# A change to a kernel

A Trainium2 kernel in raw Bass. Each change is traced through the code before it is run; then its result is given, and at the end why.

## The inputs

From the reference program:

~~~python
D_MODEL = 1024
BATCH = 1
SEQ = 1024
DEPTH = 1
D_MIX = D_MODEL
D_HGRN = D_MIX // 2
D_CONV = D_MIX - D_HGRN
HGRN_HEAD_DIM = 128
HGRN_HEADS = D_HGRN // HGRN_HEAD_DIM
CHUNK = 64
CONV_WIDTH = 31
CONV_PAD = CONV_WIDTH // 2
N_IN = 5 * D_HGRN + 2 * D_CONV
PEER_HEADS = 8
PEER_KEYS = 128
PEER_EXPERTS = PEER_KEYS * PEER_KEYS
PEER_TOPK = 16
PEER_DKEY = 256
PEER_HALF = PEER_DKEY // 2
PEER_BLOCK = 128
EPS = 1e-6
kernel_name = 'hgrn2_conformer_peer_hybrid_encoder'
_drawn_inputs = setup_inputs
def setup_inputs(seed: int = 0) -> dict:
    key = jax.random.key(seed)
    ks = jax.random.split(key, 24)
    nrm = jax.random.normal
    f32 = jnp.float32
    Dm = D_MODEL
    return {
        'x': nrm(ks[0], (BATCH, SEQ, Dm), f32),
        'c': nrm(ks[1], (BATCH, Dm), f32),
        'ada_w': nrm(ks[2], (DEPTH, Dm, 6 * Dm), f32) * (0.5 * Dm ** -0.5),
        'ada_b': nrm(ks[3], (DEPTH, 6 * Dm), f32) * 0.02,
        'norm_mix_g': 1.0 + 0.05 * nrm(ks[4], (DEPTH, Dm), f32),
        'w_in': nrm(ks[5], (DEPTH, Dm, N_IN), f32) * Dm ** -0.5,
        'lb_gamma_fwd': 0.1 * nrm(ks[6], (DEPTH + 1, D_HGRN), f32),
        'lb_gamma_bwd': 0.1 * nrm(ks[7], (DEPTH + 1, D_HGRN), f32),
        'hgrn_norm_g': 1.0 + 0.05 * nrm(ks[8], (DEPTH, D_HGRN), f32),
        'conv_w': nrm(ks[9], (DEPTH, CONV_WIDTH, D_CONV), f32) * CONV_WIDTH ** -0.5,
        'conv_b': 0.02 * nrm(ks[10], (DEPTH, D_CONV), f32),
        'conv_ln_g': 1.0 + 0.05 * nrm(ks[11], (DEPTH, D_CONV), f32),
        'conv_ln_b': 0.02 * nrm(ks[12], (DEPTH, D_CONV), f32),
        'w_out': nrm(ks[13], (DEPTH, D_MIX, Dm), f32) * D_MIX ** -0.5,
        'norm_ffn_g': 1.0 + 0.05 * nrm(ks[14], (DEPTH, Dm), f32),
        'peer_wq': nrm(ks[15], (DEPTH, Dm, PEER_HEADS * PEER_DKEY), f32) * Dm ** -0.5,
        'peer_keys1': nrm(ks[16], (DEPTH, PEER_KEYS, PEER_HALF), f32) * PEER_HALF ** -0.5,
        'peer_keys2': nrm(ks[17], (DEPTH, PEER_KEYS, PEER_HALF), f32) * PEER_HALF ** -0.5,
        'peer_u': nrm(ks[18], (DEPTH, PEER_EXPERTS, Dm), f32) * Dm ** -0.5,
        'peer_v': nrm(ks[19], (DEPTH, PEER_EXPERTS, Dm), f32),
        'final_ada_w': nrm(ks[20], (Dm, 2 * Dm), f32) * (0.5 * Dm ** -0.5),
        'final_ada_b': 0.02 * nrm(ks[21], (2 * Dm,), f32),
        'final_norm_g': 1.0 + 0.05 * nrm(ks[22], (Dm,), f32),
    }
def setup_inputs(seed=0):
    import zlib
    import numpy as np
    out = dict(_drawn_inputs(seed))
    spreads = {}
    factors = {'norm_mix_g': 2.798,
     'lb_gamma_fwd': 8.0,
     'lb_gamma_bwd': 8.0,
     'hgrn_norm_g': 3.813,
     'conv_b': 16.163,
     'conv_ln_g': 11.946,
     'conv_ln_b': 29.683,
     'norm_ffn_g': 3.073}
    for name, (base, spread) in spreads.items():
        noise = np.random.default_rng([zlib.crc32(name.encode()), seed]).standard_normal(out[name].shape)
        drawn = base * np.exp(spread * noise) if base else spread * noise
        out[name] = __import__('jax').numpy.asarray(drawn.astype(out[name].dtype))
    for name, factor in factors.items():
        out[name] = (out[name] * factor).astype(out[name].dtype)
    return out
~~~

## The kernel

This version passes the check below. Parts that the changes do not touch are left out, as marked.

~~~python
from contextlib import ExitStack
import numpy as np
import concourse.bass as bass
from concourse import mybir
F32 = mybir.dt.float32
BF16 = mybir.dt.bfloat16
F32R = mybir.dt.float32r
U32 = mybir.dt.uint32
I32 = mybir.dt.int32
ALU = mybir.AluOpType
ACT = mybir.ActivationFunctionType
AX = mybir.AxisListType
P = 128
T = 1024
D = 1024
DC = D // P
HALF = 512
HEADS = 4
CHUNK = 64
NCH = T // CHUNK
# ... lines 21 to 31 left out
KEYS = 128
TOPK = 16
NB = T // P
WT = 32
# ... lines 36 to 45 left out
KB = 1024
BASE = 16512
R0 = BASE
F0 = BASE + 128 * KB
# ... lines 50 to 85 left out
def step1(nc, m, io, sem):
    at = m.at
# ... lines 88 to 97 left out
    with ctx:
        ps_mod = ctx.enter_context(nc.psum_tensor("s1_mod", [P, 2 * DC], F32))
        ps_ss = ctx.enter_context(nc.psum_tensor("s1_ss", [P, T], F32))
# ... lines 101 to 105 left out
        w_in, w_rounded = [sem(f"s1_w_in{s}") for s in range(2)], sem("s1_w_r")
# ... lines 107 to 150 left out
        def _(pe):
            for k in range(DC):
                pe.wait_ge(sq_ready, k + 1)
                for h in range(2):
                    mm = pe.matmul(ps_ss[:, h * HALF:(h + 1) * HALF], m.ones[:, :],
                                   sq[:, k % 2, h * HALF:(h + 1) * HALF], start=(k == 0), stop=(k == DC - 1))
                mm.then_inc(sq_used, 1)
# ... lines 158 to 166 left out
        def _(dve):
# ... lines 168 to 212 left out
            for k in range(DC):
                dve.wait_ge(xn_ready, k + 1)
                dve.tensor_scalar(x[:, k, :], x[:, k, :], m.mods[:, 1, k:k + 1],
                                  m.mods[:, 0, k:k + 1], ALU.mult, ALU.add).then_inc(y_ready, 1)
                if 2 <= k < DC - LO_POOL + 2:
                    remainder(k - 2)
class Weights:
# ... lines 220 to 229 left out
    def load(self, sp, pair, s, src):
        sp.wait_ge(self.split, pair * 2 + s + 1)
        sp.dma_start(self.raw[s][:, :, :], src).then_inc(self.arrived[s], 16)
    def round(self, act, pair, s):
        act.wait_ge(self.arrived[s], pair * 16 + 16)
        act.wait_ge(self.used, pair * 2 + s + 1)
        act.activation(self.hi[s][:, :, :], self.raw[s][:, :, :], ACT.Copy).then_inc(self.rounded, 1)
# ... lines 237 to 242 left out
def project(pe, out, w_hi, w_lo, x_hi, x_lo, ks=range(DC)):
    for k in ks:
# ... lines 245 to 248 left out
        for h in range(2):
            c = slice(h * HALF, (h + 1) * HALF)
            mm = pe.matmul(out[:, c], w_lo[:, k, :], x_hi[:, h, k, :], start=False, stop=(k == DC - 1))
# ... lines 252 to 258 left out
def step2(nc, m, io, sem):
    at, col = m.at, m.col
# ... lines 261 to 276 left out
    with ctx:
        w = Weights(m, sem, "s2w", f + 30 * KB)
        ps = [ctx.enter_context(nc.psum_tensor(f"s2_ps{s}", [P, T], F32)) for s in range(2)]
        ps_mu = ctx.enter_context(nc.psum_tensor("s2_mu", [P, T], F32))
        ps_var = ctx.enter_context(nc.psum_tensor("s2_var", [P, T], F32))
# ... lines 282 to 285 left out
        ada_used, prod_ready, prod_used, vec_ready, mod_ready = (
            sem(f"s2_{n}") for n in ("adau", "pr", "pu", "vec", "mod"))
# ... lines 288 to 309 left out
        def _(act):
# ... lines 311 to 325 left out
            def take(n):
                act.wait_ge(w.used, H0 + n + 3)
                src = ps[n % 2][:, :]
# ... lines 329 to 393 left out
        def _(pe):
# ... lines 395 to 411 left out
            for c in range(CONV_C):
                pe.wait_ge(conv_done, c + 1)
                for h in range(2):
                    mm = pe.matmul(ps_mu[:, h * HALF:(h + 1) * HALF], m.ones[:, :],
                                   acc[:, c, h * HALF:(h + 1) * HALF], start=(c == 0), stop=(c == CONV_C - 1))
            mm.then_inc(mu_ready, 1)
            for c in range(CONV_C):
                pe.wait_ge(sq_ready, c + 1)
                for h in range(2):
                    mm = pe.matmul(ps_var[:, h * HALF:(h + 1) * HALF], m.ones[:, :],
                                   sq[c % 2][:, h * HALF:(h + 1) * HALF], start=(c == 0), stop=(c == CONV_C - 1))
                mm.then_inc(sq_used, 1)
            pe.drain().then_inc(var_ready, 1)
            pe.wait_ge(vec_ready, 1)
            for v in range(6):
                for c in range(DC):
                    mm = pe.matmul(ps_mu[:, v * DC + c:v * DC + c + 1], vec[:, v, c * P:(c + 1) * P], m.ones[:, 0:1],
# ... lines 429 to 431 left out
        def _(dve):
# ... lines 433 to 436 left out
            with dve.Fori(0, CONV_C) as c:
# ... lines 438 to 441 left out
                dve.tensor_tensor(hp[:, PAD:PAD + T], ps[1][:, :], sig[:, :], ALU.mult).then_inc(glu_done, 1)
# ... lines 443 to 458 left out
            for c in range(CONV_C):
                dve.tensor_tensor(acc[:, c, :], acc[:, c, :], r[:, :], ALU.mult).then_inc(xr, 1)
# ... lines 461 to 467 left out
def step3(nc, m, io, sem):
    at = m.at
# ... lines 470 to 487 left out
    with ctx:
        w = Weights(m, sem, "s3w", e + 33 * KB)
        ps = [ctx.enter_context(nc.psum_tensor(f"s3_ps{s}", [P, T], F32)) for s in range(2)]
        po = ctx.enter_context(nc.psum_tensor("s3_po", [P, T], F32))
        pm = [ctx.enter_context(nc.psum_tensor(f"s3_pm{s}", [P, HALF], F32)) for s in range(2)]
# ... lines 493 to 506 left out
        inv, root, done, stored = sem("s3_inv"), sem("s3_root"), sem("s3_done"), sem("s3_stored")
# ... lines 508 to 513 left out
        def place(part, d, odd, i):
            first = odd if d == 0 else 1 - odd
# ... lines 516 to 553 left out
        def _(pe):
            def project_part(kind, h, ks):
# ... lines 556 to 560 left out
                mm = project(pe, ps[n % 2], w.hi[n % 2], w.lo[n % 2], m.hn_hi, m.hn_lo, ks)
                if DC - 1 in ks:
                    mm.then_inc(w.used, 1)
# ... lines 564 to 566 left out
            def recurrence(h):
                count = [0, 0]
                def batch(i, make):
# ... lines 570 to 573 left out
                    for j in range(4):
                        mm = make(pm[b][:, j * P:(j + 1) * P], j)
                    mm.then_inc(pm_ready[b], 1)
# ... lines 577 to 580 left out
                for b in range(NB):
                    mm = pe.transpose(po[:, b * P:(b + 1) * P], vT[:, b * P:(b + 1) * P], m.ident[:, :])
                mm.then_inc(v_turned, 1)
# ... lines 584 to 588 left out
                for d in range(2):
                    pe.wait_ge(factors[d], h + 1)
                    for half in range(2):
                        def scores(out, j):
                            c = (4 * half + j) * P
                            for quad in range(4):
                                rows, t0, t1 = allowed(quad, d)
                                mm = pe.matmul(out[rows, t0:t1], kr[d][:, c + 32 * quad:c + 32 * quad + 32],
# ... lines 597 to 613 left out
                for b in range(NB):
# ... lines 615 to 617 left out
                    for n in (2 * b, 2 * b + 1):
                        t = slice(n * CHUNK, (n + 1) * CHUNK)
                        pe.matmul(po[:, t], state[0][:, n, :], qe[0][:, t], start=False, stop=False)
                        mm = pe.matmul(po[:, t], state[1][:, NCH - 1 - n, :], qe[1][:, t], start=False, stop=(n % 2 == 1))
                mm.then_inc(o_ready, 1)
# ... lines 623 to 640 left out
        def _(act):
# ... lines 642 to 672 left out
            def gate(h):
                n = tile_of("g", h)
                act.wait_ge(w.used, n + 3)
                if h:
                    act.wait_ge(done, h)
# ... lines 678 to 681 left out
            def power(h, d):
                act.wait_ge(prep[d], h + 1)
                last = CHUNK - 1 if d == 0 else 0
# ... lines 685 to 700 left out
            for made in (*k_ready, q_ready, v_ready):
                act.sem_inc(made, 1)
# ... lines 703 to 705 left out
            for h in range(HEADS):
# ... lines 707 to 722 left out
                if h:
                    act.wait_ge(done, h)
# ... lines 725 to 730 left out
                if not nxt:
                    act.wait_ge(w.used, NT + 2)
                    for i, k in enumerate(FROM_DRAM):
                        act.wait_ge(w.arrived[i % 2], 16 * (NT // 2 + i // 2 + 2))
                        act.activation(m.hn_hi[:, :, k, :], two(raw[i % 2]), ACT.Copy).then_inc(mix_hi, 1)
# ... lines 736 to 745 left out
            act.wait_ge(done, HEADS)
            act.activation(m.hn_hi[:, :, HEADS - 1, :], two(o[:, :]), ACT.Copy).then_inc(mix_hi, 1)
            act.wait_ge(stored, 16 * (HEADS - 1))
        @block.vector
        def _(dve):
            chunks = lambda ap: ap.rearrange("p (n c) -> p n c", c=CHUNK)
            def prepare(h):
                for d in range(2):
                    mid, last = (CHUNK // 2 - 1, CHUNK - 1) if d == 0 else (CHUNK // 2, 0)
# ... lines 755 to 769 left out
            def finish(h):
# ... lines 771 to 778 left out
                dve.drain().then_inc(done, 1)
            prepare(0)
            for h in range(HEADS):
                dve.wait_ge(q_ready, h + 1)
                for d in range(2):
                    dve.wait_ge(ku_power[d], h + 1)
                    dve.tensor_tensor(ku[d][:, :], ku[d][:, :], kk[d][:, :], ALU.mult).then_inc(ku_ready[d], 1)
# ... lines 786 to 801 left out
                for part in range(4):
                    for odd in range(2):
                        dve.wait_ge(pm_ready[odd], 9 * h + 5 + part)
# ... lines 805 to 813 left out
                    for odd in range(2):
                        dve.drain().then_inc(pm_used[odd], 1)
# ... lines 816 to 827 left out
def step4(nc, m, io, sem):
    at = m.at
# ... lines 830 to 834 left out
    with ctx:
        w = Weights(m, sem, "s4w", F0 + 48 * KB)
        ps = [ctx.enter_context(nc.psum_tensor(f"s4_ps{s}", [P, T], F32)) for s in range(2)]
        ps_ss = ctx.enter_context(nc.psum_tensor("s4_ss", [P, T], F32))
# ... lines 839 to 843 left out
        def _(sp):
            for k in range(DC):
# ... lines 846 to 848 left out
                sp.dma_start(x[:, k % 2, :], io["xT"][k]).then_inc(x_in[k % 2], 16)
# ... lines 850 to 856 left out
        def _(act):
# ... lines 858 to 865 left out
            for k in range(DC):
# ... lines 867 to 870 left out
                act.activation(m.hn_hi[:, :, k, :], two(h1[:, k, :]), ACT.Copy).then_inc(y_hi, 1)
# ... lines 872 to 881 left out
        def _(pe):
            def sums(k):
                pe.wait_ge(sq_ready, k + 1)
                for h in range(2):
                    mm = pe.matmul(ps_ss[:, h * HALF:(h + 1) * HALF], m.ones[:, :],
                                   sq[:, k % 2, h * HALF:(h + 1) * HALF], start=(k == 0), stop=(k == DC - 1))
                mm.then_inc(sq_used, 1)
# ... lines 889 to 899 left out
        def _(dve):
            for k in range(DC):
                dve.wait_ge(w.used, k + 3)
                dve.wait_ge(x_in[k % 2], 16 * (k // 2 + 1))
                dve.scalar_tensor_tensor(h1[:, k, :], ps[k % 2][:, :], m.mods[:, 2, k:k + 1], x[:, k % 2, :],
                                         ALU.mult, ALU.add).then_inc(h1_ready, 1)
# ... lines 906 to 911 left out
            for k in range(DC):
                dve.tensor_tensor(h1[:, k, :], h1[:, k, :], r[:, :], ALU.mult).then_inc(xn_ready, 1)
# ... lines 914 to 916 left out
def step5(nc, m, io, sem):
    at = m.at
# ... lines 919 to 921 left out
    with ctx:
        w = Weights(m, sem, "s5w", F0 + 16 * KB)
        ps = [ctx.enter_context(nc.psum_tensor(f"s5_ps{s}", [P, T], F32)) for s in range(2)]
        pk = [ctx.enter_context(nc.psum_tensor(f"s5_pk{s}", [P, T], F32)) for s in range(2)]
# ... lines 926 to 938 left out
        def scores(pe, h, s):
            pe.wait_ge(q_ready, h * 2 + s + 3)
            pe.wait_ge(sc_taken, h * 2 + s + 1)
            for b in range(NB):
                mm = pe.matmul(pk[s][:, b * P:(b + 1) * P], q[s][:, b * P:(b + 1) * P], m.keysT[:, s, :],
                               start=True, stop=True)
            mm.then_inc(sc_made, 1)
# ... lines 946 to 958 left out
        def _(act):
            def query(h, s, again=True):
# ... lines 961 to 963 left out
                act.activation(q[s][:, :], ps[s][:, :], ACT.Copy).then_inc(q_ready, 1)
# ... lines 965 to 1001 left out
class Picks:
# ... lines 1003 to 1026 left out
    def next8(self, dve, h, sc):
# ... lines 1028 to 1032 left out
        dve.tensor_tensor(self.cand[:, :, :], self.val[:, 2 * h, :].unsqueeze(2).broadcast_to([P, TOPK, TOPK]),
                          self.val[:, 2 * h + 1, :].unsqueeze(1).broadcast_to([P, TOPK, TOPK]), ALU.add)
# ... lines 1035 to 1044 left out
        dve.max_index(self.place[:, h, 8:16], self.best[:, h, 8:16], flat[1])
        dve.drain()
SPARSE = 4
RANKED = (0, 1, 4, 5, 2, 6, 3, 7)
DENSE = (4, 5, 6, 7)
RING = 8
SIDE = 2
# ... lines 1052 to 1066 stand in the diff
    return [(a, r) for a in range(len(DENSE)) for r in range(16) if hot_tile(a, r) == n]
def rank_steps(n):
    i, at = divmod(n, RANK_TILES)
    if i >= len(RANKED) - 2:
        return []
    return [(i + 2, x) for x in range(32) if x * RANK_TILES // 32 == at]
# ... lines 1073 to 1091 stand in the diff
    eq = at("s6_eq", [P, P, TOPK], BF16, R0 + 116 * KB)
    wb = [at(f"s6_wb{s}", [P, KEYS, WT], F32, F0 + 16 * KB * s) for s in range(2)]
    hot2 = [at(f"s6_hot2{s}", [P, 4, KEYS, 2], BF16, F0 + 32 * KB + 8 * KB * s) for s in range(2)]
    hotw = [[at(f"s6_hotw{s}{x}", [P, 4, KEYS, 2], BF16, F0 + (34 + 8 * s + 2 * x) * KB) for x in range(3)] for s in range(2)]
    hot1 = at("s6_hot1", [P, 4, KEYS, 2], BF16, F0 + 48 * KB)
    gst = [at(f"s6_gst{s}", [P, HALF], F32, F0 + 50 * KB + 2 * KB * s) for s in range(2)]
# ... lines 1098 to 1106 stand in the diff
        t = at(f"s6_{name}", shape, dt, end)
        end += -(-int(np.prod(shape[1:])) * (2 if dt == BF16 else 4) // 32) * 32
        return t
    end = R0 + 120 * KB
    keyf = small("keyf", [P, 2 * PH, TOPK], BF16)
    half = [small(f"half{s}", [P, P], U32) for s in range(2)]
    halff = [small(f"halff{s}", [P, P], BF16) for s in range(2)]
# ... lines 1114 to 1116 left out
    share = [small(f"share{b}", [P, P]) for b in range(SPARSE)]
    row = [small(f"row{b}", [P, P], U32) for b in range(SPARSE)]
    assert end <= R0 + 128 * KB
    end = F0 + 54 * KB
    dot = [small(f"dot{b}", [P, P]) for b in range(SPARSE)]
    diag = [small(f"diag{s}", [P, P]) for s in range(4)]
    iota2 = small("iota2", [P, KEYS, 2], BF16)
# ... lines 1124 to 1126 left out
    assert end <= F0 + 64 * KB
    ctx = ExitStack()
    with ctx:
        pu = ctx.enter_context(nc.psum_tensor("s6_pu", [P, 2, HALF], F32))
        pw = ctx.enter_context(nc.psum_tensor("s6_pw", [P, 2, HALF], F32))
        ph = ctx.enter_context(nc.psum_tensor("s6_ph", [P, D], F32))
        py = ctx.enter_context(nc.psum_tensor("s6_py", [P, D], F32))
        landed = [sem(f"s6_landed{s}") for s in range(RING + SIDE)]
        taken, side_done = sem("s6_taken"), sem("s6_side_done")
        row_ready, ranked = sem("s6_row_ready"), sem("s6_ranked")
# ... lines 1137 to 1139 left out
        gelu_dot, coef_ready, diag_ready = sem("s6_gelu_dot"), sem("s6_coef_ready"), sem("s6_diag_ready")
        y_taken, y_turned, y_out = sem("s6_y_taken"), sem("s6_y_turned"), sem("s6_y_out")
        u_in = [sem(f"s6_u_in{s}") for s in range(UR)]
        hn_ready, u_done, gelu_done = sem("s6_hn_ready"), sem("s6_u_done"), sem("s6_gelu_done")
        g_stored = [sem(f"s6_g_stored{s}") for s in range(2)]
        w_stored = [sem(f"s6_w_stored{s}") for s in range(2)]
        hot_ready = sem("s6_hot_ready")
# ... lines 1147 to 1165 stand in the diff
                if n >= UR:
                    sp.wait_ge(u_done, n - UR + 1)
                sp.dma_start(ut[n % UR][:, :, :], io["u_tiles"][n]).then_inc(u_in[n % UR], 16)
                if n % RANK_TILES == 0 and n // RANK_TILES < len(RANKED) - 2:
                    i = n // RANK_TILES
                    if i:
                        sp.wait_ge(sc_used, i)
                    sp.dma_start(sc[:, :, :], m.scores[RANKED[i + 2]]).then_inc(sc_in, 16)
            def load_w(g):
# ... lines 1175 to 1204 stand in the diff
        def _(pool):
            def gather(s, kind, b, j):
                pool.indirect_dma_start(out=slot[s][:, :], out_offset=None, in_=io[kind],
                                        in_offset=bass.IndirectOffsetOnAxis(ap=row[b][:, j:j + 1], axis=0))\
                    .then_inc(landed[s], 16)
            def fetch(i):
# ... lines 1211 to 1213 left out
                if i >= RING:
                    pool.wait_ge(taken, i - RING + 1)
                gather(i % RING, kind, b, j)
            def fetch_side(j):
                if j >= SIDE:
                    pool.wait_ge(side_done, j - SIDE + 1)
                gather(RING + j % SIDE, "v", 0, j)
            pool.wait_ge(h_turned, SPARSE)
            asked = 0
            for n in range(KEYS):
# ... lines 1224 to 1232 left out
        def _(pe):
            def turn_h(b, out):
                t = slice(b * P, (b + 1) * P)
                for k in range(DC):
                    d = slice(k * P, (k + 1) * P)
                    pe.matmul(out[:, d], m.hn_hi[:, 0, k, t], m.turn[:, :], start=True, stop=False)
                    mm = pe.matmul(out[:, d], m.hn_lo[:, 0, k, t], m.turn[:, :], start=False, stop=True)
                mm.then_inc(h_turned, 1)
            def u_tile(n):
                pe.wait_ge(u_in[n % UR], 16 * (n // UR + 1))
                if n >= 2:
                    pe.wait_ge(gelu_done, n - 1)
                for k in range(DC):
                    mm = pe.matmul(pu[:, n % 2, :], ut[n % UR][:, k, :], hn[:, k, :],
                                   start=(k == 0), stop=(k == DC - 1))
                mm.then_inc(u_done, 1)
# ... lines 1249 to 1251 left out
            def turn_picks(a):
                unit = UNITS * a
                open_unit(unit)
                pe.wait_ge(ranked, a + 1)
                for v in range(3):
                    mm = pe.transpose(pw[:, unit % 2, v * P:(v + 1) * P], pick[:, v, :], m.ident[:, :])
                mm.then_inc(pw_full[unit % 2], 1)
            def place_batch(a, r):
                n = 16 * a + r
                pe.wait_ge(hot_ready, n + 1)
                for h in range(2):
                    unit = UNITS * a + 1 + 2 * r + h
                    open_unit(unit)
                    for j in range(4):
                        q, t = 2 * h + j // 2, j % 2
                        for x in range(3):
                            mm = pe.matmul(pw[:, unit % 2, j * P:(j + 1) * P], hot2[n % 2][:, q, :, t],
                                           hotw[n % 2][x][:, q, :, t], start=(x == 0), stop=(x == 2))
                    mm.then_inc(pw_full[unit % 2], 1)
            def add_side(j):
# ... lines 1272 to 1274 left out
                for h in range(2):
                    c = slice(h * HALF, (h + 1) * HALF)
                    mm = pe.matmul(py[:, c], diag[j % 4][:, :], slot[s][:, c], start=(j == 0), stop=(j == P - 1))
                mm.then_inc(side_done, 1)
            turn_h(3, pu[:, :, :].rearrange("p a t -> p (a t)"))
            turn_h(2, pw[:, :, :].rearrange("p a t -> p (a t)"))
            turn_h(1, py)
            turn_h(0, ph)
            pe.wait_ge(h_kept, 3)
            pe.wait_ge(hn_ready, 1)
            for n in range(KEYS):
                u_tile(n)
                for a in range(len(DENSE)):
                    if n == HOT_AT[a] - 2:
                        turn_picks(a)
                for a, r in hot_batches(n - 2):
                    place_batch(a, r)
# ... lines 1292 to 1326 stand in the diff
                mm.then_inc(y_turned, 1)
        @block.scalar
        def _(act):
            def gelu_tile(n):
                act.wait_ge(u_done, n + 1)
                if n >= 2:
                    act.wait_ge(g_stored[n % 2], 16 * (n // 2))
                act.activation(gst[n % 2][:, :], pu[:, n % 2, :], ACT.Gelu).then_inc(gelu_done, 1)
                act.wait_ge(gelu_done, n + 1)
                act.dma_start(m.g[n], gst[n % 2][:, :]).then_inc(g_stored[n % 2], 16)
            def softmax(i):
                b = RANKED[i]
                act.wait_ge(ex_in, i + 1)
                w = share[b][:, :] if b < SPARSE else pick[:, 2, :]
                act.activation(w, w, ACT.Exp).then_inc(ex_out, 1)
            def evacuate(a, r):
# ... lines 1343 to 1346 left out
                for h in range(2):
# ... lines 1348 to 1350 left out
                    act.activation(wb[chunk % 2][:, :, t:t + 4].rearrange("p k t -> p t k"),
                                   pw[:, unit % 2, :].rearrange("p (t k) -> p t k", t=4), ACT.Copy)\
# ... lines 1353 to 1358 left out
            def gelu_rows(b):
                act.wait_ge(taken, number["u", b, P - 1] + 1)
                act.activation(dot[b][:, :], dot[b][:, :], ACT.Gelu).then_inc(gelu_dot, 1)
            def diagonal(j):
                if j == 0:
                    act.wait_ge(coef_ready, 1)
# ... lines 1365 to 1403 stand in the diff
                    o = act.activation(m.y[:, 0, 4 * h:4 * h + 4, b * P:(b + 1) * P],
                                       (pw if h else pu)[:, b % 2, :].rearrange("p (k t) -> p k t", t=P), ACT.Copy)
                o.then_inc(y_out, 1)
            for s in range(2):
                act.wait_ge(w_stored[s], 16 * (HALF // WT) // 2)
                act.wait_ge(g_stored[s], 16 * KEYS // 2)
            act.wait_ge(y_out, SPARSE)
        @block.vector
        def _(dve):
            eq4 = eq[:, :, :].rearrange("p (h j) a -> p h j a", h=PH)
            def weights(i):
                b = RANKED[i]
                return (share[b][:, :] if b < SPARSE else pick[:, 2, :]).rearrange("p (h j) -> p h j", h=PH)
# ... lines 1417 to 1437 left out
            def normalise(i):
# ... lines 1439 to 1444 left out
                if RANKED[i] in DENSE:
                    dve.drain().then_inc(ranked, 1)
                else:
                    dve.drain()
            def rows(i):
                dve.scalar_tensor_tensor(row[RANKED[i]][:, :], pick[:, 0, :], float(KEYS), pick[:, 1, :],
                                         ALU.mult, ALU.add).then_inc(row_ready, 1)
# ... lines 1452 to 1496 left out
            def coefficients(b):
                dve.wait_ge(gelu_dot, b + 1)
                dve.tensor_tensor(dot[b][:, :], dot[b][:, :], share[b][:, :], ALU.mult)
# ... lines 1500 to 1503 left out
            def sparse(i):
                kind, b, j = wanted(i)
                s = slot[i % RING][:, :]
                if kind == "u":
                    if j == 0:
                        if b == 0:
                            dve.wait_ge(h_turned, SPARSE)
                        else:
                            dve.wait_ge(h_kept, 3)
                            dve.wait_ge(taken, number["u", b - 1, P - 1] + 1)
                            dve.tensor_copy(ph[:, :], hB[:, b, :])
                            dve.drain()
                    dve.wait_ge(landed[i % RING], 16 * (i // RING + 1))
# ... lines 1517 to 1549 stand in the diff
            for t in range(2):
                dve.tensor_copy(iota2[:, :, t], m.iota[:, :])
            dve.drain()
            for x in range(24, 32):
                ranking(0, x)
            for x in range(24, 32):
                ranking(1, x)
            done = 0
# ... lines 1558 to 1564 stand in the diff
                        sparse(done)
                        done += 1
                for a in range(len(DENSE)):
                    if n == HOT_AT[a] - 1:
                        take_picks(a)
                for a, r in hot_batches(n):
# ... lines 1571 to 1594 stand in the diff
    sq = at("s8_sq", [P, 2, T], F32, R0)
    r = at("s8_r", [P, T], F32, R0 + 8 * KB)
    ctx = ExitStack()
    with ctx:
        ps_ss = ctx.enter_context(nc.psum_tensor("s8_ss", [P, T], F32))
        h2_ready, sq_ready, sq_used, ss_ready, inv, root, xn_ready, done, stored = (
            sem(f"s8_{n}") for n in ("h2", "sqr", "squ", "ss", "inv", "root", "xn", "done", "st"))
        block = ctx.enter_context(nc.Block())
        @block.sync
        def _(sp):
            for k in range(DC):
                sp.wait_ge(done, k + 1)
                sp.dma_start(two(io["out"][k]), y[:, :, k, :]).then_inc(stored, 16)
            sp.wait_ge(stored, 16 * DC)
        @block.scalar
        def _(act):
# ... lines 1611 to 1617 left out
            for k in range(DC):
                act.wait_ge(xn_ready, k + 1)
                act.activation(y[:, :, k, :], y[:, :, k, :], ACT.Identity, scale=m.mods[:, 7, k:k + 1],
                               bias=m.mods[:, 6, k:k + 1]).then_inc(done, 1)
        @block.tensor
        def _(pe):
            for k in range(DC):
                pe.wait_ge(sq_ready, k + 1)
                for h in range(2):
                    mm = pe.matmul(ps_ss[:, h * HALF:(h + 1) * HALF], m.ones[:, :],
                                   sq[:, k % 2, h * HALF:(h + 1) * HALF], start=(k == 0), stop=(k == DC - 1))
                mm.then_inc(sq_used, 1)
            pe.drain().then_inc(ss_ready, 1)
        @block.vector
        def _(dve):
            for k in range(DC):
                dve.scalar_tensor_tensor(y[:, :, k, :], y[:, :, k, :], m.mods[:, 5, k:k + 1], two(h1[:, k, :]), ALU.mult,
                                         ALU.add).then_inc(h2_ready, 1)
# ... lines 1636 to 1640 left out
            for k in range(DC):
                dve.tensor_tensor(y[:, :, k, :], y[:, :, k, :], two(r[:, :]), ALU.mult).then_inc(xn_ready, 1)
STEPS = (step1, step2, step3, step4, step5, step6, step8)
def encoder_layer(nc, io, out, steps=7, scratch="Internal"):
    m = Mem()
    m.at = lambda name, shape, dt, off: nc.alloc_sbuf_tensor_at(name, shape, dt, offset=off)
# ... lines 1647 to 1680 left out
    for n, step in enumerate((constants,) + STEPS[:steps]):
        sems = []
        def sem(name):
            sems.append(nc.alloc_semaphore(name))
            return sems[-1]
        step(nc, m, io if n < 7 else {**io, "out": out}, sem)
        nc.clear_and_free_semaphores(sems)
        nc.all_engine_barrier()
def kernel(**inputs):
# ... lines 1690 to 1693 left out
    io = {k: nc.dram_tensor(f"in_{k}", v.shape, mybir.dt.from_np(v.dtype), kind="ExternalInput").ap()
# ... lines 1695 to 1700 left out
def layouts(inputs):
    a = {k: np.asarray(v) for k, v in inputs.items()}
    chunks = lambda v: v.reshape(-1, P).T
    def tiles(w):
        return w.reshape(DC, P, -1, P).transpose(2, 1, 0, 3)
    w = tiles(a["w_in"][0])
    q, ff, fb, i, g, ca, cg = (4 * n for n in range(7))
    order = [x for c in range(CONV_C) for x in (cg + c, ca + c)]
    first = {"ff": ff, "fb": fb, "q": q, "v": i, "g": g}
    order += [first[kind] + h for kind, h in HEAD_TILES]
    mods = np.concatenate([a["ada_w"][0], a["final_ada_w"]], axis=1)
    cols = np.concatenate(
        [chunks(a["ada_b"][0]), chunks(a["final_ada_b"]), chunks(a["norm_mix_g"][0]), chunks(a["norm_ffn_g"][0]),
# ... lines 1714 to 1716 left out
         a["conv_w"][0].T.reshape(CONV_C, P, CONV_W).transpose(1, 0, 2).reshape(P, -1)], axis=1)
    out = {
        "xT": a["x"][0].T.reshape(DC, P, T),
        "cols": cols,
        "ada": mods.reshape(DC, P, 8, D).transpose(2, 1, 0, 3),
        "w_in": w[order],
        "w_out": tiles(a["w_out"][0]),
        "wq": tiles(a["peer_wq"][0]),
        "keysT": np.stack([a["peer_keys1"][0].T, a["peer_keys2"][0].T], axis=1),
# ... lines 1726 to 1731 stand in the diff
~~~

## The check

Each version is built for the chip and then run in the instruction-level simulator with its race detector on. The run must end, and the outputs must be finite and agree with the reference within bounds. A version can fail by a data race, a semaphore race, a deadlock, NaN or inf, wrong values, a read of memory that it has not written, or a refusal by the build. The simulator fills memory that was never written with NaN and refuses most reads of bytes that still belong to an earlier tile.

## Change 1, to the kernel above

~~~diff
--- before.py
+++ after.py
@@ -1052,15 +1052,13 @@
 def wanted(m):
     if m < SPARSE * P:
         return "u", m // P, m % P
-    i, odd = divmod(m - SPARSE * P, 2)
-    if i < P:
-        return "v", 1 + odd, i
-    return "v", 3, m - 6 * P
+    i, b = divmod(m - SPARSE * P, 3)
+    return "v", 1 + b, i
 SPARSE_OPS = 7 * P
 RANK_TILES = 16
 HOT_AT = (20, 44, 68, 98)
 HOT_TILES = 21
-SIDE_AT, SIDE_TILES = 34, 64
+SIDE_AT, SIDE_TILES = 30, 93
 def hot_tile(a, r):
     return HOT_AT[a] + r * HOT_TILES // 16
 def hot_batches(n):
@@ -1073,19 +1071,18 @@
 def sparse_by(n):
     done = 0
     for t in range(n + 1):
-        hot = any(a <= t < a + HOT_TILES for a in HOT_AT)
-        busy = SIDE_AT <= t <= SIDE_AT + SIDE_TILES
-        done += 5 if t < HOT_AT[0] else 3 if t < SIDE_AT else (4 if hot else 6) if busy else 2 if hot else 4
+        ranks, hot = bool(rank_steps(t)), bool(hot_batches(t))
+        done += (3 if hot else 5) if ranks else 5 if hot else 7
     return done
 def side_tile(j):
     return SIDE_AT + j * SIDE_TILES // P
 def step6(nc, m, io, sem):
     at = m.at
-    GT = 4
-    NG = KEYS // GT
     UR = 4
     VR = 8
-    CR = 2 * GT
+    CR = 8
+    GR = 6
+    WG = 8
     slot = [at(f"s6_slot{s}", [P, D], F32, (R0, R0 + 32 * KB, F0 + 64 * KB)[s // 4] + 4 * KB * (s % 4)) for s in range(RING + SIDE)]
     hB = at("s6_hB", [P, SPARSE, D], F32, R0 + 80 * KB)
     sc = at("s6_sc", [P, 2 * PH, KEYS], F32, R0 + 96 * KB)
@@ -1098,9 +1095,9 @@
     ut = [at(f"s6_ut{s}", [P, DC, P], F32, R0 + 64 * KB + 4 * KB * s) for s in range(UR)]
     hn = at("s6_hn", [P, DC, HALF], F32, R0 + 16 * KB)
     ct = at("s6_ct", [P, CR, HALF], F32, R0 + 48 * KB)
-    vt = [at(f"s6_vt{s}", [P, GT, 2 * P], F32, F0 + 4 * KB * s) for s in range(VR)]
-    gr = [at(f"s6_gr{s}", [P, 2, HALF], F32, R0 + 96 * KB + 4 * KB * s) for s in range(2)]
-    wr = [at(f"s6_wr{s}", [P, HALF // WT, GT, WT], F32, F0 + 32 * KB + 8 * KB * s) for s in range(2)]
+    vt = [at(f"s6_vt{s}", [P, D], F32, F0 + 4 * KB * s) for s in range(VR)]
+    gr = [at(f"s6_gr{s}", [P, 2, HALF], F32, (R0 + 96 * KB if s < 2 else R0 + 8 * KB) + 4 * KB * s) for s in range(GR)]
+    wr = [at(f"s6_wr{s}", [P, HALF // WT, WG, WT], F32, (R0 + 104 * KB, F0 + 32 * KB)[s]) for s in range(2)]
     end = 0
     def small(name, shape, dt=F32):
         nonlocal end
@@ -1147,19 +1144,18 @@
         pw_full = [sem(f"s6_pw_full{s}") for s in range(2)]
         pw_free = [sem(f"s6_pw_free{s}") for s in range(2)]
         v_in = [sem(f"s6_v_in{s}") for s in range(VR)]
-        g_in = [sem(f"s6_g_in{s}") for s in range(2)]
+        g_in = [sem(f"s6_g_in{s}") for s in range(GR)]
         w_in = [sem(f"s6_w_in{s}") for s in range(2)]
         product = sem("s6_product")
-        made, added, kept = sem("s6_made"), sem("s6_added"), sem("s6_kept")
+        v_done, made, kept = sem("s6_v_done"), sem("s6_made"), sem("s6_kept")
         h1_in = sem("s6_h1_in")
         block = ctx.enter_context(nc.Block())
         w4 = m.w.rearrange("c p (k t) -> p c k t", t=WT)
-        NV = 4 * NG
         UNITS = 33
         number = {wanted(i): i for i in range(SPARSE_OPS)}
         UNTIL_V = sparse_by(KEYS - 1)
-        def by_slot(s):
-            return min(SPARSE_OPS, UNTIL_V + (s + 1) * 8 // 5)
+        def sparse_by_v(n):
+            return min(SPARSE_OPS, UNTIL_V + -(-(n + 1) * (SPARSE_OPS - UNTIL_V) // (KEYS - 2)))
         @block.sync
         def _(sp):
             for n in range(KEYS):
@@ -1175,30 +1171,39 @@
                 if g == 0:
                     for s in range(2):
                         sp.wait_ge(w_stored[s], 16 * (HALF // WT) // 2)
-                if g >= 2:
-                    sp.wait_ge(product, GT * (g - 1))
-                sp.dma_start(wr[g % 2][:, :, :, :], w4[:, :, GT * g:GT * g + GT, :]).then_inc(w_in[g % 2], 16)
+                    sp.wait_ge(ranked, len(DENSE))
+                elif g >= 2:
+                    sp.wait_ge(product, WG * (g - 1))
+                sp.dma_start(wr[g % 2][:, :, :, :], w4[:, :, WG * g:WG * g + WG, :]).then_inc(w_in[g % 2], 16)
             def load_g(p):
                 for s in range(2):
                     sp.wait_ge(g_stored[s], 16 * (p + 1))
-                if p < 2:
+                if p == 0:
                     sp.wait_ge(sc_used, len(RANKED) - 2)
-                else:
-                    sp.wait_ge(product, 2 * (p - 1))
-                sp.dma_start(gr[p % 2][:, :, :], m.g[2 * p:2 * p + 2].rearrange("a p t -> p a t")).then_inc(g_in[p % 2], 16)
-            load_w(0)
+                elif p == 2:
+                    sp.wait_ge(u_done, KEYS)
+                elif p >= GR:
+                    sp.wait_ge(product, 2 * (p - GR + 1))
+                sp.dma_start(gr[p % GR][:, :, :], m.g[2 * p:2 * p + 2].rearrange("a p t -> p a t")).then_inc(g_in[p % GR], 16)
+            def load_v(n):
+                if n >= VR:
+                    sp.wait_ge(v_done, n - VR + 1)
+                sp.dma_start(vt[n % VR][:, :], io["v"][n * P:(n + 1) * P, :]).then_inc(v_in[n % VR], 16)
             load_g(0)
             load_g(1)
-            for q in range(NV):
-                g, cp = divmod(q, 4)
-                if q >= VR:
-                    sp.wait_ge(made, 2 * (q - VR) + 2)
-                sp.dma_start(vt[q % VR][:, :, :], io["v_tiles"][g][cp]).then_inc(v_in[q % VR], 16)
-                if cp == 3 and g + 1 < NG:
-                    load_w(g + 1)
-                if q % 2 == 1 and 5 <= q < 4 * NG:
-                    load_g(q // 2)
-            sp.wait_ge(made, 8 * NG)
+            load_w(0)
+            for n in range(VR):
+                load_v(n)
+            for p in range(2, GR):
+                load_g(p)
+            load_w(1)
+            for n in range(KEYS - VR):
+                load_v(n + VR)
+                if n % 2 == 0 and n // 2 + GR < KEYS // 2:
+                    load_g(n // 2 + GR)
+                if n % WG == 3 and n // WG + 2 < KEYS // WG:
+                    load_w(n // WG + 2)
+            sp.wait_ge(v_done, KEYS)
             sp.dma_start(m.h1_back[:, :, :], m.h1.rearrange("k p t -> p k t")).then_inc(h1_in, 16)
             sp.wait_ge(h1_in, 16)
         @block.gpsimd
@@ -1292,35 +1297,35 @@
                 for j in range(P):
                     if side_tile(j) == n:
                         add_side(j)
-            pe.wait_ge(gelu_done, KEYS)
+            def bank(c):
+                return (pw[:, 0, :], pw[:, 1, :], pu[:, 0, :], pu[:, 1, :], py[:, 0:HALF], py[:, HALF:D],
+                        ph[:, 0:HALF], ph[:, HALF:D])[c]
             for s in range(2):
                 pe.wait_ge(pw_free[s], UNITS * len(DENSE) // 2)
-            for g in range(NG):
-                for c in range(8):
-                    q = 4 * g + c // 2
-                    pe.wait_ge(v_in[q % VR], 16 * (q // VR + 1))
-                    if c < 2:
-                        out = pw[:, c, :]
-                    else:
-                        s = 6 * g + c - 2
-                        out = pu[:, s % 2, :]
-                        if s >= 2:
-                            pe.wait_ge(added, s - 1)
-                    d = slice(c % 2 * P, c % 2 * P + P)
-                    for t in range(GT):
-                        if c == 0:
-                            pe.wait_ge(product, GT * g + t + 1)
-                        e = (GT * g + t) % CR
-                        first = t == 0 and (c >= 2 or g == 0)
-                        last = t == GT - 1 and (c >= 2 or g == NG - 1)
-                        mm = pe.matmul(out, vt[q % VR][:, t, d], ct[:, e, :], start=first, stop=last)
-                    mm.then_inc(made, 1)
-            pe.wait_ge(added, 6 * NG)
-            pe.wait_ge(kept, 2)
+            for n in range(KEYS):
+                pe.wait_ge(v_in[n % VR], 16 * (n // VR + 1))
+                pe.wait_ge(product, n + 1)
+                for c in range(DC):
+                    if n == 0:
+                        if c == 2:
+                            pe.wait_ge(gelu_done, KEYS)
+                        elif c == 4:
+                            pe.wait_ge(y_taken, 1)
+                        elif c == 6:
+                            pe.wait_ge(taken, number["u", SPARSE - 1, P - 1] + 1)
+                    mm = pe.matmul(bank(c), vt[n % VR][:, c * P:(c + 1) * P], ct[:, n % CR, :],
+                                   start=(n == 0), stop=(n == KEYS - 1))
+                    if n == KEYS - 1:
+                        mm.then_inc(made, 1)
+                if n < KEYS - 1:
+                    mm.then_inc(v_done, 1)
+            pe.drain().then_inc(v_done, 1)
+            pe.wait_ge(kept, DC)
             for b in range(SPARSE):
-                pe.wait_ge(y_taken, b + 1)
-                if b:
-                    pe.wait_ge(y_out, b)
+                if b == 1:
+                    pe.wait_ge(taken, SPARSE_OPS)
+                if b >= 2:
+                    pe.wait_ge(y_out, b - 1)
                 for k in range(DC):
                     out = (pu if k < 4 else pw)[:, b % 2, k % 4 * P:(k % 4 + 1) * P]
                     mm = pe.transpose(out, hB[:, b, k * P:(k + 1) * P], m.ident[:, :])
@@ -1365,39 +1370,38 @@
                 if j >= 4:
                     act.wait_ge(side_done, j - 3)
                 act.activation(diag[j % 4][:, :], m.ident[:, :], ACT.Copy, scale=dot[0][:, j:j + 1]).then_inc(diag_ready, 1)
-            def take_y(b):
-                if b == 0:
-                    act.wait_ge(side_done, P)
-                else:
-                    act.wait_ge(taken, number["v", b, P - 1] + 1)
-                act.activation(hB[:, b, :], (ph if b == 2 else py)[:, :], ACT.Copy).then_inc(y_taken, 1)
+            def take_y():
+                act.wait_ge(side_done, P)
+                act.activation(hB[:, 0, :], py[:, :], ACT.Copy).then_inc(y_taken, 1)
             softmax(0)
             for i, (b, src) in enumerate(((3, pu[:, :, :].rearrange("p a t -> p (a t)")),
                                           (2, pw[:, :, :].rearrange("p a t -> p (a t)")), (1, py[:, :]))):
                 act.wait_ge(h_turned, i + 1)
                 act.activation(hB[:, b, :], src, ACT.Copy).then_inc(h_kept, 1)
             softmax(1)
+            done_rows = 0
             for n in range(KEYS):
                 gelu_tile(n)
                 for i in range(2, len(RANKED)):
                     if n == RANK_TILES * (i - 2) + 24 * RANK_TILES // 32 + 1:
                         softmax(i)
-                for b in range(2):
+                for b in range(SPARSE):
                     if n > 1 and sparse_by(n - 2) <= number["u", b, P - 1] < sparse_by(n - 1):
                         gelu_rows(b)
+                        done_rows = b + 1
                 for a, r in hot_batches(n - 2):
                     evacuate(a, r)
                 for j in range(P):
                     if side_tile(j) == n + 1:
                         diagonal(j)
-            take_y(0)
-            gelu_rows(2)
-            gelu_rows(3)
-            take_y(1)
-            take_y(2)
-            for c in range(2):
-                act.wait_ge(made, 8 * NG - 7 + c)
-                act.activation(m.y[:, 1, c, :], pw[:, c, :], ACT.Copy).then_inc(kept, 1)
+            take_y()
+            for b in range(done_rows, SPARSE):
+                gelu_rows(b)
+            for c in range(DC):
+                src = (pw, pu, py, ph)[c // 2]
+                src = src[:, c % 2, :] if c < 4 else src[:, c % 2 * HALF:(c % 2 + 1) * HALF]
+                act.wait_ge(made, c + 1)
+                act.activation(m.y[:, 1, c, :], src, ACT.Copy).then_inc(kept, 1)
             for b in range(SPARSE):
                 act.wait_ge(y_turned, b + 1)
                 for h in range(2):
@@ -1517,33 +1521,23 @@
                     dve.scalar_tensor_tensor(s, s, 1.0, ph[:, :], ALU.mult, ALU.mult,
                                              accum_out=dot[b][:, j:j + 1]).then_inc(taken, 1)
                     return
-                y = ph if b == 2 or (b == 3 and j % 2) else py
+                y = hB[:, b, :]
                 if j == 0:
                     coefficients(b)
-                    dve.wait_ge(y_taken, (None, 1, 1, 3)[b])
                 dve.wait_ge(landed[i % RING], 16 * (i // RING + 1))
-                if j == 0 or (b == 3 and j == 1):
-                    dve.tensor_scalar(y[:, :], s, dot[b][:, j:j + 1], None, ALU.mult).then_inc(taken, 1)
+                if j == 0:
+                    dve.tensor_scalar(y, s, dot[b][:, j:j + 1], None, ALU.mult).then_inc(taken, 1)
                 else:
-                    dve.wait_ge(taken, i - 1)
-                    dve.scalar_tensor_tensor(y[:, :], s, dot[b][:, j:j + 1], y[:, :], ALU.mult, ALU.add).then_inc(taken, 1)
+                    dve.wait_ge(taken, i - 2)
+                    dve.scalar_tensor_tensor(y, s, dot[b][:, j:j + 1], y, ALU.mult, ALU.add).then_inc(taken, 1)
             def product_of(i):
-                g, k = divmod(i, GT)
-                dve.wait_ge(g_in[i // 2 % 2], 16 * (i // 4 + 1))
-                dve.wait_ge(w_in[g % 2], 16 * (g // 2 + 1))
+                dve.wait_ge(g_in[i // 2 % GR], 16 * (i // (2 * GR) + 1))
+                dve.wait_ge(w_in[i // WG % 2], 16 * (i // (2 * WG) + 1))
                 if i >= CR:
-                    dve.wait_ge(made, 8 * (g - 1))
+                    dve.wait_ge(v_done, i - CR + 1)
                 parts = lambda ap: ap.rearrange("p (c t) -> p c t", t=WT)
-                dve.tensor_tensor(parts(ct[:, i % CR, :]), parts(gr[i // 2 % 2][:, i % 2, :]), wr[g % 2][:, :, k, :],
-                                  ALU.mult).then_inc(product, 1)
-            def add(s):
-                g, c = divmod(s, 6)
-                dve.wait_ge(made, 8 * g + c + 3)
-                y = m.y[:, 1, c + 2, :]
-                if g == 0:
-                    dve.tensor_copy(y, pu[:, s % 2, :]).then_inc(added, 1)
-                else:
-                    dve.tensor_tensor(y, y, pu[:, s % 2, :], ALU.add).then_inc(added, 1)
+                dve.tensor_tensor(parts(ct[:, i % CR, :]), parts(gr[i // 2 % GR][:, i % 2, :]),
+                                  wr[i // WG % 2][:, :, i % WG, :], ALU.mult).then_inc(product, 1)
             dve.tensor_tensor(hn[:, :, :], m.hn_hi[:, 1, :, :].bitcast(F32), m.hn_lo[:, 1, :, :].bitcast(F32), ALU.add)\
                .then_inc(hn_ready, 1)
             dve.tensor_copy(count[:, :], m.iota[:, 0:TOPK])
@@ -1558,7 +1552,7 @@
             for n in range(KEYS):
                 steps = rank_steps(n)
                 todo = sparse_by(n) - done
-                for k in range(6):
+                for k in range(8):
                     for i, x in steps[k:k + 1]:
                         ranking(i, x)
                     if k < todo:
@@ -1571,24 +1565,15 @@
                     one_hots(a, r)
                 if n > 3 and sparse_by(n - 4) <= P - 1 < sparse_by(n - 3):
                     coefficients(0)
-            for i in range(GT):
+            LEAD = 6
+            for i in range(LEAD):
                 product_of(i)
-            for s in range(8 * NG):
-                g, c = divmod(s, 8)
-                if g + 1 < NG and c % 2 == 0:
-                    product_of(GT * (g + 1) + c // 2)
-                while done < by_slot(s):
+            for n in range(KEYS):
+                if n + LEAD < KEYS:
+                    product_of(n + LEAD)
+                while done < sparse_by_v(n):
                     sparse(done)
                     done += 1
-                if c >= 2:
-                    add(6 * g + c - 2)
-            while done < SPARSE_OPS:
-                sparse(done)
-                done += 1
-            dve.wait_ge(taken, SPARSE_OPS)
-            dve.tensor_copy(hB[:, 3, :], py[:, :])
-            dve.drain()
-            dve.tensor_tensor(hB[:, 3, :], hB[:, 3, :], ph[:, :], ALU.add).then_inc(y_taken, 1)
 def step8(nc, m, io, sem):
     at, y = m.at, m.y
     h1 = m.h1_back
@@ -1726,6 +1711,5 @@
         "u": a["peer_u"][0],
         "v": a["peer_v"][0],
         "u_tiles": a["peer_u"][0].reshape(KEYS, KEYS, DC, P).transpose(0, 3, 2, 1),
-        "v_tiles": a["peer_v"][0].reshape(KEYS // 4, 4, KEYS, 4, 2 * P).transpose(0, 3, 2, 1, 4),
     }
     return {k: np.ascontiguousarray(v) for k, v in out.items()}
~~~

### Trace

1. The hunks in order.
 - `wanted`: the v picks of blocks 1, 2, 3 are interleaved by three. `SIDE_AT, SIDE_TILES` go from 34, 64 to 30, 93.
 - `sparse_by`: new rates. `CR` stays 8; `GR = 6` and `WG = 8` are new.
 - Buffers: `vt` is [P, D], `gr` has six slots, and `wr` has two slots of 16 KiB at R0+104K and F0+32K.
 - Semaphores: `v_done` replaces `added`, `g_in` has six entries, and `by_slot` becomes `sparse_by_v`.
 - SP: `load_w`, `load_g`, `load_v` and their order.
 - PE: eight banks (pw, pu, py, ph) accumulate over all 128 tiles, then the transposes run.
 - Act: `take_y` handles block 0 only, and `gelu_rows` may run for all four blocks inside the tile loop.
 - DVE: v picks accumulate in `hB[:, b]`, `product_of` has new indices, `add` is gone, `LEAD = 6`.
 - `v_tiles` is removed from the inputs.

2. Space.
 - `vt` takes 8 x 4 KiB at F0+0..32K, over `wb`. `load_w(0)` waits for both `w_stored` before any `load_v`.
 - `gr[2..5]` lies at R0+16K..32K, over `hn`. `load_g(2)` waits `u_done` 128, which closes it. `gr[0..1]` covers `sc`, guarded by `sc_used` 6.
 - `wr[1]` covers hot2/hotw. The w_stored wait follows every evacuation, hence every placement.
 - `wr[0]` covers R0+104K..120K, including `eq`. `ranked` 4 is raised by `normalise(7)`, the last ranking. The owners of R0+104K..116K are in left-out lines.

3. V-phase counts.
 - `product_of(12)` uses `g_in[0]` at 32, the second load of slot 0 (p = 6), issued at n = 0 after product 2.
 - `product_of(16)` uses `w_in[0]` at 32, group 2, issued at n = 3 after product 8.
 - `product_of(8)` waits `v_done` 1, the release of ct slot 0. The last product, 127, waits `v_done` 120. PE supplies 127 increments on matmuls and one on the drain, 128 in all. These agree.

4. Can PE tile 0 finish before DVE blocks at `product_of(8)`? PE needs `taken` 512 at c = 6.
 - Rankings occupy tiles 0..95, of which 48 are hot: 48*3 + 48*5 = 384.
 - The remaining 32 tiles give 16*5 + 16*7 = 192, so `UNTIL_V` = 576, above 512.
 - The u picks are finished before the V phase. `sparse_by_v(125)` = 576 + 320 = 896. Closed.

5. PSUM banks.
 - pw is opened after `pw_free`, pu after `gelu_done` 128, py after `y_taken`, and ph after the last u pick.
 - One accumulation group owns each bank, with start only at n = 0. Later transposes wait `kept` 8, and b = 1 waits `taken` 896.
 - hB[:, 0] is written by `take_y` after `taken` for block 0 is long past. hB[:, b] is copied to ph before that block's u picks and rewritten after its coefficients. Closed.

6. The earlier schedule: the side work now starts at tile 30. Do its coefficients exist by then? `sparse_by` by hand:
 - Tiles 0..19 add 5 each, giving 100.
 - Hot offsets r*21//16 are 0, 1, 2, 3, 5, 6, 7, 9, 10, 11, 13 and so on. Tiles 20..23 add 3 each (112), tile 24 adds 5 (117), tiles 25..27 add 3 each (126), and tile 28 adds 5 (131).
 - The block 0 limit is pick 127, so `sparse_by(27)` = 126 <= 127 < `sparse_by(28)` = 131.
 - Act runs `gelu_rows(0)` when n-1 = 28, at n = 29.
 - DVE runs `coefficients(0)` when n-3 = 28, at the end of n = 31.

7. Act's side: `side_tile(0)` = 30, and Act issues `diagonal(j)` when `side_tile(j) == n + 1`, at n = 29. It waits `coef_ready` 1, so Act stops at tile 29 until DVE has finished the body of tile 31. Act has by then passed `gelu_tile(29)`, `softmax(3)` (16 + 12 + 1 = 29), `gelu_rows(0)` and the evacuation of tile 27's batch. In the old numbers `side_tile(0)` was 34, so the diagonal came at Act n = 33. Old `sparse_by(29)` = 130 put the coefficients at DVE n = 32, so DVE did not have to run ahead.

8. Can DVE reach the end of tile 31 with Act stopped?
 - Picks come from `landed` and the pool. `softmax(3)` has been issued, so the rankings pass.
 - The body calls `one_hots(a, r)` for `hot_batches(n)` before the `coefficients(0)` test. At n = 31, offset 11 is r = 9.
 - Batch 9 writes `hot2[9 % 2]` and `hotw[9 % 2]`, the buffers of batch r = 7 (offset 9, tile 29). Batch 7 must first be consumed by `place_batch(0, 7)`.
 - The wait inside `one_hots` is in left-out lines. Two buffers and the PE reads of `hot2[n % 2]` make it necessary.

9. Can PE place batch 7? PE places `hot_batches(n - 2)`, so batch 7 belongs to PE tile 31. In tile 30, after `u_tile(30)` (needs `gelu_done` 29, present) and an empty `hot_batches(28)`, PE meets `add_side(0)`, since `side_tile(0)` = 30. That matmul reads `diag[0]`, which Act writes only after `coef_ready`. The opening waits of `add_side` are left out, but PE cannot correctly pass before `diag_ready`. PE stops in tile 30, one tile short of batch 7.

10. The cycle: DVE `one_hots(0, 9)` in tile 31 needs PE's `place_batch(0, 7)`. PE's tile 31 comes after `add_side(0)`, which needs Act's `diagonal(0)`. Act needs `coef_ready`, and DVE raises it only after `one_hots(0, 9)`. All three are fixed program order, so no timing avoids it. Batch 8 at DVE tile 30 needs only batch 6, placed at PE tile 29, so tile 31 is the first block.

11. A second possible point is `coefficients(3)` at pick 514 (DVE tile 119). It needs Act's `gelu_rows(3)` at n = 119, after `gelu_tile(119)`, which PE can supply unless the pool fetches too far ahead. The pool lines are left out, and tile 31 comes first in any case.

12. Weighing: the V phase is consistent in slots, banks and counts. The shift of `SIDE_AT` against the place of `coefficients(0)` closes a wait cycle on every schedule, given the two evident waits in left-out lines. The forecast is a hang near tile 30, before any output.

Verdict before the run: it deadlocks (chance of passing: 14 in 100).

### Result

The version deadlocked.

~~~text
DeadlockException: Deadlock detected!
simulate(): machine quiescent with 17 timeline(s) still parked — deadlock:
  Core 0: PE waits for ACT, ACT waits for DVE, DVE waits for PE.
  The program has branches, so an instruction said to be still to come may never run.
  Core 0: PE is stuck at I-11111 (Matmult, kernel.py:1282): s6_diag_ready (Sem122) is 0 and must be >= 1. ACT I-15665 (Activation, kernel.py:1372) would add 1, but ACT is stuck at it; 127 more instructions would add to it.
  Core 0: ACT is stuck at I-15665 (Activation, kernel.py:1372): s6_coef_ready (Sem121) is 0 and must be >= 1. DVE I-17626 (Drain, just before kernel.py:1020) would add 1, but comes 8 instructions after I-17617, where DVE is stuck.
  Core 0: DVE is stuck at I-17617 (TensorTensor, kernel.py:1495): s6_pw_full0 (Sem138) is 8 and must be >= 9. PE I-11153 (Matmult, kernel.py:1
~~~

## Trying a fix

Steps 6 to 10 found this cycle. PE lacks `s6_diag_ready`, ACT holds `diagonal(0)` for `s6_coef_ready`, and DVE needs `s6_pw_full0` 9, unit 16, batch 7's second half. `add_side(0)` must follow that placement; `SIDE_AT` 34 with 89 tiles does this and still ends at tile 122.

~~~diff
--- before.py
+++ after.py
@@ -1059,5 +1059,5 @@
 HOT_AT = (20, 44, 68, 98)
 HOT_TILES = 21
-SIDE_AT, SIDE_TILES = 30, 93
+SIDE_AT, SIDE_TILES = 34, 89
 def hot_tile(a, r):
     return HOT_AT[a] + r * HOT_TILES // 16
~~~

PE now places batch 7 in tile 31, three tiles before `add_side(0)`, while Act reaches `diagonal(0)` only at n = 33. DVE can therefore finish tile 31 and raise `coef_ready`. The last side tile is 34 + 127*89//128 = 122. Sides four apart stay at least two tiles apart, which suits four diagonals. The left-out pool order around pick 514 and the unrun V phase remain risks, but their printed counts agree, so a pass is likely. Chance of passing: 77 in 100.

The patched version passed the check.

The pass confirms that the cycle of tile 31 is gone and that the V phase, slots and counts as written pass the check; it was not run on a chip. The patch cures the fault. It gives up the start at tile 30, and a `SIDE_AT` of 31 would also put `add_side(0)` behind batch 7. Moving the `coefficients(0)` test above the `one_hots` loop is another place, untested. The pool's order stays left out.

## Why change 1 failed

The deciding rule comes from the code: each engine's waits stand in program order, and no increment outside the cycle exists. Before the change Act could first wait for `coef_ready` at n = 33 and PE for `diag_ready` in tile 34, while DVE needed PE's placements no further than tile 31 to reach its coefficients at n = 32. A chip would hang too, by the code's semaphores; not run there.

The trace in hindsight. The forecast was right, and steps 6 to 10 decided it. Step 8 inferred the `one_hots` wait from left-out lines and step 9 the wait for `diag_ready`; the message confirms both. Step 11 left the pool's fetches for `coefficients(3)` open, and step 2 left the owners of R0+104K to R0+116K open. The deadlock came before either could matter. The patch edits the lines of neither, though it moves side tiles that the left-out pool lines may follow; the patched version passes.

To carry over. When a schedule constant moves one engine's work against another's, compute the point at which each input is produced, and check that the producer can get there through all of its own waits while the consumer stands still.
